# A change to a kernel

A Trainium2 kernel in Tile for eight cores. Each change is traced through the code before it is run; then its result is given, and at the end why.

## The inputs

From the reference program:

~~~python
D_MODEL = 1024
BATCH = 1
SEQ = 512
DEPTH = 2
GRID_W = 64
CTX_LEN = 256
HEAD_DIM = 64
ATTN_W = D_MODEL // 2
N_Q_HEADS = ATTN_W // HEAD_DIM
N_KV_HEADS = max(1, N_Q_HEADS // 4)
GQA_GROUP = N_Q_HEADS // N_KV_HEADS
KV_W = N_KV_HEADS * HEAD_DIM
ROPE_AXIS_DIM = HEAD_DIM // 2
ROPE_THETA = 10000.0
Q_BLOCK = 128
FOURIER_W = D_MODEL // 4
FOURIER_GROUPS = 4
FOURIER_GROUP_DIM = FOURIER_W // FOURIER_GROUPS
HYENA_W = D_MODEL - ATTN_W - FOURIER_W
HYENA_BANDS = 16
HYENA_EMB = 1 + 2 * HYENA_BANDS
HYENA_FILTER_W = 64
HYENA_FAST_DECAY = 0.3
HYENA_SLOW_DECAY = 1.5
HYENA_TARGET = 1e-2
MIX_W = ATTN_W + FOURIER_W + HYENA_W
Q0 = 0
K0 = ATTN_W
V0 = K0 + KV_W
F0 = V0 + KV_W
H0 = F0 + FOURIER_W
IN_W = H0 + 3 * HYENA_W
D_FF = int(math.ceil(8 * D_MODEL / 3 / 128)) * 128
NORM_EPS = 1e-6
kernel_name = 'hybrid_attn_fourier_hyena_dit'
~~~

The reference program's inputs, by name, type and shape, before any split over the cores:

~~~text
x: bfloat16 [1, 512, 1024]
c: bfloat16 [1, 1024]
ctx: bfloat16 [1, 256, 1024]
c_ctx: bfloat16 [1024]
w_mod: bfloat16 [2, 1024, 6144]
b_mod: bfloat16 [2, 6144]
g_pre_mix: bfloat16 [2, 1024]
g_post_mix: bfloat16 [2, 1024]
g_pre_ffn: bfloat16 [2, 1024]
g_post_ffn: bfloat16 [2, 1024]
w_in: bfloat16 [2, 1024, 1792]
g_q: bfloat16 [2, 64]
g_k: bfloat16 [2, 64]
w_fourier: bfloat16 [2, 256, 256]
w_hy_conv: bfloat16 [2, 3, 768]
b_hy_conv: bfloat16 [2, 768]
hy_w1: bfloat16 [2, 33, 64]
hy_b1: bfloat16 [2, 64]
hy_fr1: bfloat16 [2, 64]
hy_w2: bfloat16 [2, 64, 64]
hy_b2: bfloat16 [2, 64]
hy_fr2: bfloat16 [2, 64]
hy_w3: bfloat16 [2, 64, 512]
hy_bias: bfloat16 [2, 256]
w_out: bfloat16 [2, 1024, 1024]
w_up: bfloat16 [2, 1024, 5632]
w_ffn_conv: bfloat16 [2, 3, 5632]
b_ffn_conv: bfloat16 [2, 5632]
w_down: bfloat16 [2, 2816, 1024]
~~~

## The kernel

This version passes the check below. Parts that the changes do not touch are left out, as marked.

~~~python
import math
import ml_dtypes
import numpy as np
from concourse import bass, mybir
from concourse.replica_groups import get_cc_xor_peer_info
F32 = mybir.dt.float32
F16 = mybir.dt.float16
BF16 = mybir.dt.bfloat16
AF = mybir.ActivationFunctionType
OP = mybir.AluOpType
AX = mybir.AxisListType
GROUPS = [list(range(8))]
EPS = 1e-6
def input_shard_spec():
    return {}
def make_constants():
    L = 512
    n = np.arange(L, dtype=np.float64)
    fa = 2 * np.pi * np.outer(n, n + 0.5) / 1024.0
    fd = np.stack([np.cos(fa), -np.sin(fa)], axis=1).reshape(4, 128, 2, L).transpose(1, 0, 2, 3)
    odd = 2 * np.pi * np.outer(n + 0.5, n + 0.5) / 1024.0
    sc = np.stack([np.cos(odd), np.sin(odd)], axis=1)
# ... lines 23 to 66 left out
def kernel(tc, ins, outs):
# ... lines 68 to 72 left out
    V, S, P, T, D = nc.vector, nc.scalar, nc.gpsimd, nc.tensor, nc.sync
# ... lines 74 to 79 left out
    ):
        def mm(name, dtype=F32):
            return ps.tile([128, 512 if dtype == F32 else 1024], dtype, tag="mm", bufs=4, name=name)
        def big(name):
            return ps.tile([128, 1024], F32, tag="big", bufs=2, name=name)
        def warm(n):
            pw = mm("p_warm")
            for _ in range(n):
                T.matmul(pw[:], ones16[:], zeros[:], start=True, stop=True)
        def half(name):
            return ps.tile([128, 512], F32, tag="big", bufs=2, name=name)
        hold = [None]
        box = {}
        def after(token):
            hold[0] = token
        def behind(token, inst):
            if token is not None:
                tc.add_manual_dep(
                    inst.ins,
                    token.ins.name,
                    mybir.DependencyInfo(mybir.DependencyClass.Sync, mybir.DependencyReason.DATA),
                    reason="behind an arrival",
                )
        loaded = [None]
        def load(out, in_, eng=None):
            inst = (eng or D).dma_start(out=out, in_=in_)
            if hold[0] is not None:
                tc.add_manual_dep(
                    inst.ins,
                    hold[0].ins.name,
                    mybir.DependencyInfo(mybir.DependencyClass.Sync, mybir.DependencyReason.DATA),
                    reason="loads leave the queues to the exchange",
                )
            loaded[0] = inst
        def load_wmod(l, c0, c1, tag, bufs):
            w = wts.tile([128, 2048 if tag == "wf" else 8192], BF16, tag=tag, bufs=bufs, name="wmod")
            return w[:, 0 : c1 - c0], ins["w_mod"][l, ds(pid * 128, 128), c0:c1]
        def load_win(l):
            wa = wts.tile([128, 8, 256], BF16, tag="wa", bufs=1, name="wa")
            wh = wts.tile([128, 8, 96], BF16, tag="wh", bufs=1, name="wh")
            return wa, wh
        def start_win(l, w, part=(0, 1)):
            wa, wh = w
            src = ins["w_in"][l, :, :].rearrange("(k p) n -> p k n", p=128)
            if 0 in part:
                load(out=wa[:, :, 0:64], in_=src[:, :, ds(pid * 64, 64)])
                load(out=wa[:, :, 64:128], in_=src[:, :, ds((pid // 4) * 64 + 512, 64)])
                load(out=wa[:, :, 128:192], in_=src[:, :, ds((pid // 4) * 64 + 640, 64)])
                load(out=wa[:, :, 192:256], in_=src[:, :, ds((pid // 2) * 64 + 768, 64)])
            if 1 in part:
                for n in range(3):
                    load(out=wh[:, :, 32 * n : 32 * n + 32], in_=src[:, :, ds(pid * 32 + 1024 + 256 * n, 32)])
        idb = cst.tile([128, 128], BF16, name="idb")
        r0 = cst.tile([2, 128], BF16, name="r0")
        rm = cst.tile([96, 128], BF16, name="rm")
        ra = cst.tile([16, 128], BF16, name="ra")
        rb = cst.tile([48, 128], BF16, name="rb")
        rhy = cst.tile([4, 128], BF16, name="rhy")
        xob = act.tile([96, 1024], BF16, name="xob")
        wma, wma_src = load_wmod(0, 0, 2048, "wf", 1)
        first = cst.tile([1, 2], F32, name="first")
# ... lines 141 to 151 left out
        zt = act.tile([66, 768], F16, name="zt", tag="sq", bufs=1)
        w1b = cst.tile([66, 2, 64], BF16, name="w1b")
# ... lines 154 to 164 left out
        csl = cst.tile([128, 2], F16, name="csl")
# ... lines 166 to 171 left out
        HY = 0
        w2d = cst.tile([128, 128], BF16, name="w2d")
# ... lines 174 to 176 left out
        w3b = cst.tile([128, 2, 32], BF16, name="w3b")
        dec = cst.tile([128, 6, 2, 32], F32, name="dec")
        hyb = cst.tile([128, 2, 32], BF16, name="hyb")
        sc = cst.tile([128, 4, 2, 512], F16, name="sc")
        rope = cst.tile([128, 2, 6, 64], F16, name="rope")
        gqk = cst.tile([128, 2, 2, 64], BF16, name="gqk")
        rh = cst.tile([8, 96], BF16, name="rh")
        cs = cst.tile([128, 4, 2, 512], F16, name="cs")
        fd = wts.tile([128, 4, 2, 512], F16, tag="wu", bufs=1, name="fd")
        ch = cst.tile([128, 32], F16, name="ch")
        rf = cst.tile([16, 352], BF16, name="rf")
        ident = cst.tile([128, 128], F32, name="ident")
        V.tensor_copy(ident[:], idb[:])
        id16 = cst.tile([128, 128], F16, name="id16")
        V.tensor_copy(id16[:], idb[:])
        mhalf = cst.tile([128, 16], F32, name="mhalf")
        V.memset(mhalf[:], -0.5)
        ones16 = cst.tile([128, 128], F16, name="ones16")
        V.memset(ones16[:], 1.0)
        zeros = cst.tile([128, 512], F16, name="zeros")
        V.memset(zeros[:], 0.0)
        eps = cst.tile([128, 1], F32, name="eps")
        V.memset(eps[:], EPS)
        onesb = cst.tile([128, 128], BF16, name="onesb")
        V.memset(onesb[:], 1.0)
        ones32 = cst.tile([96, 128], F32, name="ones32")
        V.memset(ones32[:], 1.0)
        def modulate_start(parts, every, meanwhile=lambda: None):
            p, cols, mine = modulate_mm(parts)
            return modulate_send(parts, every, cols, mine, meanwhile)
        def modulate_mm(parts):
            p = mm("p_mod")
            cols = sum(w.shape[1] // 128 for _, _, w in parts)
            mine = cst.tile([128, 2 * cols], F32, name=f"mine{cols}")
# ... lines 211 to 218 left out
            return p, cols, mine
        def modulate_send(parts, every, cols, mine, meanwhile=lambda: None):
            ef = every[:, :, 0 : 2 * cols]
            with tc.collective(replica_groups=GROUPS, shared_outs=[ef], sems=1) as cc:
                (recv,) = cc.sems
                inc = cc.remote_dma_broadcast_einops(ef, mine[:], remote_sem=recv, repeat="R p f -> S p R f")
                meanwhile()
                box["token"] = cc.wait_inc(recv, inc, acquire=[ef])
            return parts, cols, ef
        def modulate_finish(state):
            parts, cols, ef = state
            res = cst.tile([128, cols, 2], F32, name=f"res{cols}")
# ... lines 231 to 241 left out
        def pre_gain(mod, l, s_sh, gain):
            g = cst.tile([128, 8, 2], F32, name="gsc", tag="gsc", bufs=4)
            gb = gain.unsqueeze(2).to_broadcast([128, 8, 2])
            V.scalar_tensor_tensor(g[:], mod[l, s_sh + 1], 1.0, gb, OP.add, OP.mult)
            return g, mod[l, s_sh]
        def post_gain(mod, l, s, gain):
            g = cst.tile([128, 8, 2], F32, name="gpo", tag="gpo", bufs=4)
            V.tensor_tensor(g[:], mod[l, s], gain.unsqueeze(2).to_broadcast([128, 8, 2]), OP.mult)
            return g
        xc = act.tile([128, 8, 96], F32, name="xc")
        gt = act.tile([128, 3, 8, 96], F16, name="gt")
        P.memset(gt[96:128, 2, :, :], 0.0)
        ssx = cst.tile([128, 96], F32, name="ssx")
        def over_j(ap, nj=8):
            return ap.unsqueeze(1).to_broadcast([128, nj, ap.shape[-1]])
        def side(ap, v, w):
            return ap[:, :, v : v + 1].to_broadcast([128, ap.shape[1], w])
        def col_sum(p1, col, sq, ntk, js=range(8), first=True, last=True):
            for j in js:
                T.matmul(
                    p1[0:ntk, col : col + 1], sq[:, j, 0:ntk], onesb[:, 0:1], start=first and j == js[0], stop=last and j == js[-1]
                )
        def rsqrt(src, ntk, name):
            r = wrk.tile([96, 1], F32, name="r", tag=name)
            box["first"] = V.tensor_scalar(r[0:ntk], src, 1.0 / 1024, EPS, OP.mult, OP.add)
            P.tensor_tensor(r[0:ntk], r[0:ntk], mhalf[0:ntk, 0:1], OP.pow)
            return r
        def spread(r, ntk, name):
            dg = wrk.tile([96, 96], F32, name="dg", tag="dg", bufs=1)
            V.tensor_scalar_mul(dg[0:ntk, 0:ntk], ident[0:ntk, 0:ntk], r[0:ntk])
            p2 = mm(name)
            T.matmul(p2[:, 0:ntk], ones32[0:ntk, :], dg[0:ntk, 0:ntk], start=True, stop=True)
            return p2
        NJ = 6
        def exchange(ox, oc, meanwhile=lambda: None):
            hx = act.tile([128, 8, 512], F16, tag="hx", bufs=1, name="hx")
            hc = act.tile([128, 8, 256], F16, tag="hc", bufs=1, name="hc")
# ... lines 279 to 292 left out
        def gained(pre, ntk):
            g = pre[0]
            xg = act.tile([128, 8, 96], F32, name="xg", tag="xg", bufs=1)
            P.tensor_tensor(xg[:, :, 0:64], xc[:, :, 0:64], side(g, 0, 64), OP.mult)
            if ntk == 96:
                P.tensor_tensor(xg[:, :, 64:96], xc[:, :, 64:96], side(g, 1, 32), OP.mult)
            return xg
        SPLIT = ((0, 5), (5, 8))
        def all_sum(p, sq, ntk, js=range(8), first=True, last=True):
            for j in js:
                T.matmul(p[:, 0:ntk], onesb[:], sq[:, j, 0:ntk], start=first and j == js[0], stop=last and j == js[-1])
        def norm_factor(src, ntk, name):
            r = wrk.tile([128, 96], F32, name="r", tag=name, bufs=1)
            S.activation(r[:, 0:ntk], src, AF.Abs_reciprocal_sqrt, bias=eps[:], scale=1.0 / 1024)
            return r
        def advance(halves, ga, pre, ntk, xg=None, dst=None, table=AF.Silu, meanwhile=lambda: None):
            with tc.manual_schedule(
                engines={mybir.EngineType.DVE, mybir.EngineType.Pool, mybir.EngineType.Activation, mybir.EngineType.PE}
            ):
                return advance_body(halves, ga, pre, ntk, xg, dst, table, meanwhile)
        def advance_body(halves, ga, pre, ntk, xg, dst, table, meanwhile):
            sq = act.tile([128, 8, 96], BF16, name="sqn", tag="sqn")
            m2 = act.tile([128, 8, 96], BF16, name="m2n", tag="m2", bufs=1)
            xm = act.tile([128, 8, 96], BF16, name="xmn", tag="qn", bufs=1)
            m = act.tile([128, 8, 96], F32, name="mres", tag="mres")
# ... lines 318 to 344 left out
            mg = act.tile([128, 8, 96], F32, name="mg", tag="m1", bufs=1)
# ... lines 346 to 349 left out
            t = wrk.tile([128, 96], F32, name="t", tag="tss", bufs=1)
# ... lines 351 to 360 left out
            ox = act.tile([128, 8, 64], F16, name="ox", tag="ox", bufs=1)
# ... lines 362 to 368 left out
            if ntk == 96:
                oc = act.tile([128, 8, 32], F16, name="oc", tag="oc", bufs=1)
# ... lines 371 to 378 left out
            if table is not None:
                touch = cst.tile([1, 1], F32, name="touch", tag="touch", bufs=1)
# ... lines 381 to 384 left out
        def filter_hidden():
            rcb = cst.tile([128, 4], F32, name="rcy")
# ... lines 387 to 389 left out
            fsc = cst.tile([128, 2], F32, name="fsc")
# ... lines 391 to 393 left out
            fsb = cst.tile([128, 2], F32, name="fsb")
# ... lines 395 to 398 left out
            h1 = act.tile([128, 768], F16, name="h1", tag="qn", bufs=1)
            h2 = wrk.tile([128, 768], F16, name="h2", tag="pr")
            w1s = w1b[:].rearrange("e l f -> e (l f)")
            pairs = ((w1s, zt, h1), (w2d[:], h1, h2))
            def hidden_stage(stage):
# ... lines 404 to 407 left out
                t = act.tile([128, 768], F32, name="ft", tag="m1", bufs=1)
                k = act.tile([128, 768], F32, name="fk", tag="m2", bufs=1)
# ... lines 410 to 412 left out
                def last(eng=V):
                    eng.tensor_scalar(k[:], t[:], magic, magic, OP.add, OP.subtract)
                    eng.tensor_tensor(t[:], t[:], k[:], OP.subtract)
                    S.activation(dst[:], t[:], AF.Sin, scale=6.283185)
                return last
            return h2, hidden_stage
        def filter_taps(h2):
            pm = wrk.tile([128, 4, 3, 2, 32], F16, name="pm", tag="ptt")
            snorm = cst.tile([128, 3, 32], F32, name="snorm")
            abs_ = []
            def case_taps(case):
# ... lines 424 to 433 left out
                hd = wrk.tile([128, 4, 2, 32], F32, name="hd", tag="hd", bufs=3)
# ... lines 435 to 440 left out
                ab = wrk.tile([128, 4, 2, 32], F16, name="ab", tag="ab", bufs=3)
# ... lines 442 to 460 left out
        def filter_spectra(pm):
            kr = cst.tile([128, 4, 3, 32], F32, name="kr")
            ki = cst.tile([128, 4, 3, 32], F32, name="ki")
# ... lines 464 to 478 left out
        def spectra_scaled(snorm, kr, ki, pfs):
            sb = snorm[:].rearrange("p a c -> p (a c)").unsqueeze(1).to_broadcast([128, 4, 96])
            for k, pf in zip((kr, ki), pfs):
                V.tensor_tensor(
                    k[:].rearrange("p j a c -> p j (a c)"), pf[:, 0:384].rearrange("p (j f) -> p j f", j=4), sb, OP.mult
                )
            hyb32 = cst.tile([128, 2, 32], F32, name="hyb32")
            P.tensor_scalar(hyb32[:], hyb[:], 1.0 / 32.0, None, OP.mult)
            for case, l in enumerate((0, 1, 0)):
                P.tensor_tensor(
                    kr[:, :, case, :], kr[:, :, case, :], hyb32[:, l, :].unsqueeze(1).to_broadcast([128, 4, 32]), OP.add
                )
        def rope_tables(l, token=None):
            cg = cst.tile([128, 6, 2, 64], F32, name="cg", tag="cg", bufs=1)
            sg = cst.tile([128, 6, 2, 64], F32, name="sg", tag="sg", bufs=1)
# ... lines 494 to 507 left out
        every = act.tile([128, 8, 96], F32, name="everya", tag="gr", bufs=1)
        sq0 = act.tile([128, 8, 96], BF16, name="sqn", tag="sqn")
        ssq0 = cst.tile([96, 1], F32, name="ssq0")
        junk = act.tile([96, 1024], F16, name="junk", tag="qkt", bufs=1)
        rmc = cst.tile([128, 96], F32, name="rmc")
        rca = cst.tile([128, 16], F32, name="rca")
        xg = act.tile([128, 8, 96], F32, name="xg", tag="xg", bufs=1)
        def first_norm():
# ... lines 516 to 523 left out
            xn = act.tile([96, 1024], F16, name="xn", tag="cx", bufs=1)
# ... lines 525 to 555 left out
        ox = act.tile([128, 8, 64], F16, name="ox", tag="ox", bufs=1)
        oc = act.tile([128, 8, 32], F16, name="oc", tag="oc", bufs=1)
        warm(4)
        last = box["stage"](1)
        for v, lo, hi, o, js in (
            (0, 0, 64, ox, slice(0, 4)),
            (0, 0, 64, ox, slice(4, 8)),
            (1, 64, 96, oc, slice(0, 8)),
        ):
# ... lines 565 to 569 left out
        hx, hc = exchange(ox, oc, lambda: box.update(rope=rope_tables(0)))
        cg, sg = box["rope"]
        def first_squares():
            S.activation(sq0[:], xc[:], AF.Square)
            p2 = mm("p_st")
            all_sum(p2, sq0, 96)
            S.copy(ssx[:], p2[:, 0:96])
        warm(8)
        def all_taps():
            taps, case_taps = filter_taps(box["h2"])
            for case in range(3):
                case_taps(case)
            box["taps"] = taps
        startup.__exit__(None, None, None)
        def load_wout(l):
            wo = wts.tile([128, 8, 1024], BF16, tag="wo", bufs=1, name="wo")
            wf = wts.tile([128, 2, 1024], BF16, tag="wf", bufs=1, name="wf")
            return wo, wf
        def start_wf(l, w):
            wo, wf = w
            load(out=wf[:], in_=ins["w_out"][l, 512:768, :].rearrange("(t p) n -> p t n", p=128))
        def start_wout(l, w):
            wo, wf = w
            load(out=wo[0:64, :, :], in_=ins["w_out"][l, 0:512, :].rearrange("(s p) n -> p s n", p=64))
            load(out=wo[96:128, :, 0:256], in_=ins["w_fourier"][l, :, :].rearrange("(r k) n -> k r n", k=32))
            load(out=wo[64:96, :, :], in_=ins["w_out"][l, 768:1024, :].rearrange("(s p) n -> p s n", p=32))
        def load_wup(l):
            return wts.tile([128, 8, 2, 352], BF16, tag="wu", bufs=1, name="wu")
        def start_wup(l, wu):
            src = ins["w_up"][l, :, :].rearrange("(k p) n -> p k n", p=128)
            for gv in range(2):
                load(out=wu[:, :, gv, :], in_=src[:, :, ds(pid * 352 + gv * 2816, 352)])
        def load_wdown(l, i, part=(0, 8), wd=None):
            m = 128 if i < 2 else 96
            if wd is None:
                wd = wts.tile([128, 8, 1024], BF16, tag="wd", bufs=3, name="wd")
            rows = ins["w_down"][l, :, :].rearrange("(r q) n -> q r n", q=352)
            rs = slice(*part)
            load(out=wd[0:m, rs, :], in_=rows[128 * i : 128 * i + m, rs, :])
            return wd
# ... lines 610 to 612 left out
        load(out=hyb[:], in_=ins["hy_bias"][:, ds(pid * 32, 32)].partition_broadcast(128))
        w_out = [load_wout(0), None]
        load(out=fd[:], in_=const["fd"][:, :, :, :])
        load(out=sc[:], in_=const["sc"][:, :, :, :])
# ... lines 617 to 619 left out
        load(out=wmb, in_=wmb_src)
        for n, name in enumerate(("g_post_mix", "g_pre_ffn", "g_post_ffn")):
            load(out=rb[16 * n : 16 * n + 16, :], in_=ins[name][:, :].rearrange("l (j p) -> (l j) p", p=128))
        for gv in range(2):
# ... lines 624 to 630 left out
        start_wout(0, w_out[0])
        w_up = [load_wup(0), None]
        w_down = [[load_wdown(0, 0, (0, 4))], []]
        def alltoall(dst, src):
            with tc.collective(replica_groups=GROUPS, shared_outs=[dst], sems=1) as cc:
                (recv,) = cc.sems
                inc = cc.remote_dma_broadcast_einops(dst, src, remote_sem=recv, rearrange="R p S f -> S p R f")
                box["token"] = cc.wait_inc(recv, inc, acquire=[dst])
        def mixer(*args):
            with tc.manual_schedule(
                engines={mybir.EngineType.PE, mybir.EngineType.DVE, mybir.EngineType.Activation, mybir.EngineType.Pool}
            ):
                return mixer_body(*args)
        def mixer_body(l, hx, hc, cg, sg):
            wa, wh = w_in[l]
            ntk = 96 if l == 0 else 64
            nw = 2 if l == 0 else 1
            mix = act.tile([128, 8, ntk], F16, name="mix", tag="mix", bufs=1)
            def tok(t, j):
                if t < 4:
                    return hx[:, j, 128 * t : 128 * t + 128]
                return hc[:, j, 128 * (t - 4) : 128 * (t - 3)]
            vf = act.tile([128, 6, 128], F16, name="vf", tag="vf", bufs=1)
            qk = act.tile([128, 6, 2, 64], F16, name="qk", tag="qk", bufs=1)
            live = {}
            def project(b):
                full = l == 0 or b < 2
                q0 = 0 if full else 1
                nq = 2 - q0
                c0, c1 = (0, 256) if full else (64, 192)
                pa = mm("p_a")
                for j0 in (0, 4):
                    for u in range(2):
                        for j in range(j0, j0 + 4):
                            T.matmul(
                                pa[:, 256 * u + c0 : 256 * u + c1],
# ... lines 667 to 670 left out
                            )
                pv = pa[:].rearrange("p (u c) -> p u c", u=2)
                bs = slice(2 * b, 2 * b + 2)
                sq = wrk.tile([128, 2, nq, 64], F32, name="sq", tag="sqq")
                S.activation(sq[:], pv[:, :, c0:128].rearrange("p u (q d) -> p u q d", d=64), AF.Square)
                S.copy(vf[:, bs, 0 : c1 - 128], pv[:, :, 128:c1])
                ssq = wrk.tile([128, 2 * nq], F32, name="ssq", tag="ssq")
                V.tensor_reduce(ssq[:], sq[:].rearrange("p t q d -> p (t q) d"), AX.X, OP.add)
                S.activation(ssq[:], ssq[:], AF.Abs_reciprocal_sqrt, bias=eps[:], scale=1.0 / 64)
                live[b] = ssq, q0, nq, pv
            def rotate(b):
                ssq, q0, nq, pv = live[b]
                bs = slice(2 * b, 2 * b + 2)
                pq = pv[:, :, 64 * q0 : 128].rearrange("p u (q d) -> p u q d", d=64)
                m1 = wrk.tile([128, 2, nq, 64], F32, name="m1", tag="m1q")
                m2 = wrk.tile([128, 2, nq, 64], F32, name="m2", tag="m2q")
                V.tensor_tensor(m1[:], pq, cg[:, bs, q0:2, :], OP.mult)
                qh = pv[:, :, 64 * q0 : 128].rearrange("p u (a h d) -> p u a h d", h=2, d=16)
                shv = sg[:, bs, q0:2, :].rearrange("p u q (a h d) -> p u (q a) h d", a=2, h=2)
                mh = m2[:].rearrange("p u q (a h d) -> p u (q a) h d", a=2, h=2)
                for h in range(2):
                    V.tensor_tensor(mh[:, :, :, h, :], qh[:, :, :, 1 - h, :], shv[:, :, :, h, :], OP.mult)
                (P if b < 2 else V).tensor_tensor(m1[:], m1[:], m2[:], OP.add)
                live[b] = ssq, q0, nq, m1
            def scale(b):
                ssq, q0, nq, m1 = live.pop(b)
                V.tensor_tensor(
                    qk[:, 2 * b : 2 * b + 2, q0:2, :],
                    m1[:],
                    ssq[:].rearrange("p (t q) -> p t q", q=nq).unsqueeze(3).to_broadcast([128, 2, nq, 64]),
                    OP.mult,
                )
            cx = act.tile([96, 512], F32, name="cx", tag="cx", bufs=1)
            cc_ = act.tile([96, 256], F32, name="cc_", tag="cc_", bufs=1)
            u16 = act.tile([32, 768], F16, name="u16", tag="u16", bufs=1)
            phs = {}
            HW = ((cx, 512, 0, hx), (cc_, 256, 512, hc))
            def hyena_in(w):
                dst, n, off, src = HW[w]
                ph = mm("p_h")
                for j in range(8):
                    T.matmul(ph[0:96, 0:n], wh[:, j, :], src[:, j, :], start=j == 0, stop=j == 7)
                phs[w] = ph
                S.activation(dst[:], ph[0:96, 0:n], AF.Identity, bias=hw[3], scale=hw[1])
            def hyena_conv(w, part):
                dst, n, off, src = HW[w]
                pt = phs[w][0:96, 0:n]
                if part == 0:
                    V.scalar_tensor_tensor(dst[:, 1:n], pt[:, 0 : n - 1], hw[0], dst[:, 1:n], OP.mult, OP.add)
                else:
                    V.scalar_tensor_tensor(dst[:, 0 : n - 1], pt[:, 1:n], hw[2], dst[:, 0 : n - 1], OP.mult, OP.add)
            def hyena_gate(w):
                dst, n, off, src = HW[w]
                V.tensor_tensor(u16[:, off : off + n], dst[32:64, :], dst[64:96, :], OP.mult)
            qkt = act.tile([64, 2, 768], F16, name="qkt", tag="qkt", bufs=1)
            def heads_x():
                for q in (1, 0):
                    pt = mm("p_qkt", F16)
                    for t in range(4):
                        T.transpose(pt[0:64, 128 * t : 128 * t + 128], qk[:, t, q, :], id16[:])
                    if q == 1:
                        V.tensor_copy(qkt[:, q, 0:512], pt[0:64, 0:512])
                    else:
                        S.copy(qkt[:, q, 0:512], pt[0:64, 0:512])
            def heads_ctx():
                pt = mm("p_qkc", F16)
                q0 = l
                for q in range(q0, 2):
                    for t in range(2):
                        T.transpose(pt[0:64, 256 * q + 128 * t : 256 * q + 128 * t + 128], qk[:, 4 + t, q, :], id16[:])
                V.tensor_copy(
                    qkt[:, q0:2, 512:768], pt[0:64, 256 * q0 : 512].rearrange("p (q t) -> p q t", t=256)
                )
            o16 = act.tile([128, 6, 64], F16, name="o16", tag="o16", bufs=1)
            def scores(t):
                wid = 768 if t < 4 else 256
                pss = big("p_s")
                qt = qkt[:, 0, 128 * t : 128 * t + 128]
                if t < 4:
                    T.matmul(pss[:, 0:512], qt, qkt[:, 1, 0:512], start=True, stop=True)
                    T.matmul(pss[:, 512:768], qt, qkt[:, 1, 512:768], start=True, stop=True)
                else:
                    T.matmul(pss[:, 0:256], qt, qkt[:, 1, 512:768], start=True, stop=True)
                mx = wrk.tile([128, 1], F32, name="mx", tag="mx", bufs=3)
                V.reduce_max(mx[:], pss[:, 0:wid], axis=AX.X)
                V.tensor_scalar_mul(mx[:], mx[:], -0.125)
                pr = wrk.tile([128, 768], F16, name="pr", tag="pr")
                sm = wrk.tile([128, 1], F32, name="sm", tag="sm", bufs=3)
                S.activation(pr[:, 0:wid], pss[:, 0:wid], AF.Exp, bias=mx[:], scale=0.125, accum_out=sm[:])
                live[t] = pr, sm
            def flip(t, eng):
                pr, sm = live[t]
                n = 6 if t < 4 else 2
                ppt = mm("p_pt", F16)
                for i in range(n):
                    T.transpose(ppt[:, 128 * i : 128 * i + 128], pr[:, 128 * i : 128 * i + 128], id16[:])
                ptt = wrk.tile([128, 768], F16, name="ptt", tag="ptt")
                if eng is V:
                    V.tensor_copy(ptt[:, 0 : 128 * n], ppt[:, 0 : 128 * n])
                else:
                    S.copy(ptt[:, 0 : 128 * n], ppt[:, 0 : 128 * n])
                live[t] = ptt, sm
            def weigh(t):
                ptt, sm = live.pop(t)
                chunks = range(6) if t < 4 else range(4, 6)
                V.reciprocal(sm[:], sm[:])
                po = mm("p_o")
                for n, c in enumerate(chunks):
                    T.matmul(
                        po[:, 0:64], ptt[:, 128 * n : 128 * n + 128], vf[:, c, 0:64], start=n == 0, stop=n == len(chunks) - 1
                    )
                V.tensor_scalar_mul(o16[:, t, :], po[:, 0:64], sm[:])
            def attn_out(w):
                t0, ntl = ((0, 4), (4, 2))[w]
                lo, hi = ((0, 64), (64, 96))[w]
                pt = mm("p_ot", F16)
                for t in range(ntl):
                    T.transpose(pt[0:64, 128 * t : 128 * t + 128], o16[:, t0 + t, :], id16[:])
                V.tensor_copy(mix[0:64, :, lo:hi], pt[0:64, 0 : 128 * ntl].rearrange("p (r t) -> p r t", r=8))
            ut = act.tile([128, 4, 2, 32], F16, name="ut", tag="ut", bufs=1)
            def hyena_turn():
                pu = mm("p_ut", F16)
                for t in range(6 if l == 0 else 4):
                    T.transpose(pu[:, 32 * t : 32 * t + 32], u16[:, 128 * t : 128 * t + 128], id16[0:32, 0:32])
                V.tensor_copy(ut[:, :, 0, :], pu[:, 0:128].rearrange("p (t c) -> p t c", c=32))
                if l == 0:
                    V.tensor_copy(ut[:, 0:2, 1, :], pu[:, 128:192].rearrange("p (t c) -> p t c", c=32))
            def hyena_forward():
                pd = mm("p_dft")
                for j in range(4):
                    for q in range(2):
                        col = 128 * j + 64 * q
                        for t in range(4):
                            w = 2 if (t < 2 and l == 0) else 1
                            T.matmul(
                                pd[:, col : col + 32 * w],
# ... lines 807 to 812 left out
            def hyena_middle(pd):
                kr, ki, _ = box["spectra"]
                ab = act.tile([128, 4, 2, 2, 32], F16, name="yab", tag="yab", bufs=1)
                t1 = act.tile([128, 4, 2, 2, 32], F32, name="t1", tag="m1", bufs=1)
                t2 = act.tile([128, 4, 2, 2, 32], F32, name="t2", tag="m2", bufs=1)
                pdv = pd[:].rearrange("p (j q w c) -> p j q w c", j=4, q=2, w=2)
                for w in range(nw):
# ... lines 820 to 827 left out
                    V.scalar_tensor_tensor(t2[:, :, 1, w, :], pdv[:, :, 0, w, :], -1.0, ki[:, :, case, :], OP.mult, OP.mult)
                    P.tensor_tensor(ab[:, :, :, w, :], t1[:, :, :, w, :], t2[:, :, :, w, :], OP.add)
                return ab
            def hyena_back(ab, w):
                n = (512, 256)[w]
                py = mm("p_y")
                for j in range(4):
                    for q in range(2):
                        T.matmul(
                            py[64:96, 0:n],
                            ab[:, j, q, w, :],
                            sc[:, j, q, 0:n],
                            start=j == 0 and q == 0,
                            stop=j == 3 and q == 1,
                        )
                dst = (cx, cc_)[w]
                lo, hi = ((0, 64), (64, 96))[w]
                V.scalar_tensor_tensor(
                    mix[64:96, :, lo:hi],
                    py[64:96, 0:n].rearrange("p (r t) -> p r t", r=8),
                    1.0 / 16.0,
                    dst[0:32, :].rearrange("p (r t) -> p r t", r=8),
                    OP.mult,
                    OP.mult,
                )
            gg = act.tile([128, 768], F16, name="gg", tag="gg", bufs=1)
            def fourier_in(w):
                n = (512, 256)[w]
                t0, ntl = ((0, 4), (4, 2))[w]
                pg = mm("p_g")
                for q in range(2):
                    for t in range(ntl):
                        rhs = cs[:, t, q, :] if w == 0 else cs[:, t, q, 0:512:2]
                        T.matmul(pg[64 * q : 64 * q + 64, 0:n], vf[:, t0 + t, 64:128], rhs, start=t == 0, stop=t == ntl - 1)
                S.activation(gg[:, 512 * w : 512 * w + n], pg[:, 0:n], AF.Copy, scale=1.0 / math.sqrt(n))
            def fourier_out(w):
                n = (512, 256)[w]
                pq = mm("p_fy")
                T.matmul(pq[96:128, 0:n], ch[:], gg[:, 512 * w : 512 * w + n], start=True, stop=True)
                lo, hi = ((0, 64), (64, 96))[w]
                S.copy(mix[96:128, :, lo:hi], pq[96:128, 0:n].rearrange("p (r t) -> p r t", r=8))
            touch = cst.tile([1, 1], F32, name="touch", tag="touch", bufs=1)
            if l == 0:
# ... lines 871 to 873 left out
                rch = cst.tile([96, 8], F32, name="rch")
                p = mm("p_rh", BF16)
                T.transpose(p[0:96, 0:8], rh[:], idb[0:8, 0:8])
                V.tensor_copy(rch[:], p[0:96, 0:8])
                box["rch"] = rch
                hw = [rch[:, 3 * l + n : 3 * l + n + 1] for n in range(3)] + [rch[:, 6 + l : 7 + l]]
                project(1)
                scale(0)
                rotate(1)
                project(2)
                S.activation(touch[:], zeros[0:1, 0:1], AF.Exp)
                scale(1)
                rotate(2)
                hyena_in(0)
                heads_x()
                filter_norms(box["taps"])
                scale(2)
                hyena_in(1)
                heads_ctx()
# ... lines 893 to 895 left out
                hyena_conv(0, 1)
                warm(2)
                flip(0, S)
                scores(2)
# ... lines 900 to 902 left out
                hyena_conv(1, 1)
                box["spectra"] = filter_spectra(box["taps"][0])
                weigh(0)
                hyena_gate(0)
                hyena_gate(1)
                weigh(1)
                spectra_scaled(box["taps"][1], *box["spectra"])
                flip(2, S)
                scores(4)
# ... lines 912 to 922 left out
                first_squares()
                warm(1)
                flip(4, V)
                attn_out(0)
                weigh(4)
                fourier_out(0)
                warm(2)
                flip(5, V)
                hyena_back(ab, 0)
# ... lines 932 to 936 left out
                fourier_out(1)
                warm(4)
                fill_conv()
            else:
                rch = box["rch"]
                hw = [rch[:, 3 * l + n : 3 * l + n + 1] for n in range(3)] + [rch[:, 6 + l : 7 + l]]
                project(0)
                rotate(0)
                project(1)
                scale(0)
                rotate(1)
                project(2)
                S.activation(touch[:], zeros[0:1, 0:1], AF.Exp)
                scale(1)
                rotate(2)
                hyena_in(0)
                heads_x()
                scale(2)
                fourier_in(0)
                heads_ctx()
# ... lines 957 to 961 left out
                hyena_gate(0)
                warm(2)
                flip(0, V)
                scores(2)
# ... lines 966 to 969 left out
                pd = hyena_forward()
                warm(2)
                weigh(1)
                ab = hyena_middle(pd)
                flip(2, V)
                warm(2)
                weigh(2)
                hyena_back(ab, 0)
                flip(3, S)
                warm(2)
                weigh(3)
                warm(1)
                attn_out(0)
            rec = act.tile([128, 8, ntk], F16, name="mixr", tag="mixr", bufs=1)
            alltoall(rec[:], mix[:])
            S.activation(touch[:], mix[0:1, 0, 0:1], AF.Abs_reciprocal_sqrt)
            if l == 0:
                fill_gains()
            else:
                box["xg"] = gained(box[1][2], 64)
            warm(3 if l == 0 else 7)
            wo, wf = w_out[l]
            pf = mm("p_ff")
# ... lines 993 to 1001 left out
            ff = act.tile([128, 2, ntk], F16, name="ff", tag="u16", bufs=1)
            S.copy(ff[:].rearrange("p t n -> p (t n)"), pf[:, 0 : 2 * ntk])
            pb = [half("p_mix"), half("p_mix")]
            for a, (j0, j1) in enumerate(SPLIT):
                for j in range(j0, j1):
                    for r in range(8):
                        T.matmul(
                            pb[a][:, ntk * (j - j0) : ntk * (j - j0 + 1)],
                            wo[0:96, r, 128 * j : 128 * j + 128],
                            rec[0:96, r, :],
                            start=j == j0 and r == 0,
                            stop=False,
                        )
                for j in range(j0, j1):
                    for t in range(2):
                        T.matmul(
                            pb[a][:, ntk * (j - j0) : ntk * (j - j0 + 1)],
                            wf[:, t, 128 * j : 128 * j + 128],
                            ff[:, t, :],
                            start=False,
                            stop=j == j1 - 1 and t == 1,
                        )
            return pb
        def ffn(*args):
            with tc.manual_schedule(
                engines={mybir.EngineType.PE, mybir.EngineType.DVE, mybir.EngineType.Activation, mybir.EngineType.Pool}
            ):
                return ffn_body(*args)
        def ffn_body(l, hx, hc, fill):
            wu, wd = w_up[l], w_down[l]
            ntk = 96 if l == 0 else 64
            fcn = [0]
            rec = act.tile([128, 3, 8, ntk], F16, name="gr", tag="gr", bufs=1)
            pb = [half("p_dn"), half("p_dn")]
            def up(i):
                m = 128 if i < 2 else 96
                for n, lo, hi, src in ((512, 0, 64, hx), (256, 64, 96, hc))[: 2 if l == 0 else 1]:
                    cv = []
                    pus = [mm("p_u"), mm("p_u")]
                    for j0, j1 in ((0, 4), (4, 8)) if i == 0 and lo == 0 else ((0, 8),):
                        for gv in range(2):
                            for j in range(j0, j1):
                                T.matmul(
                                    pus[gv][0:m, 0:n],
                                    wu[:, j, gv, 128 * i : 128 * i + m],
                                    src[:, j, :],
                                    start=j == 0,
                                    stop=j == 7,
                                )
                    for gv in range(2):
                        c = act.tile([128, 512], F32, name="fc", tag=("qn", "m1", "m2", "sq")[fcn[0] % 4], bufs=1)
                        fcn[0] += 1
                        k0 = 6 * gv + 3 * l
                        kb = 12 + 2 * gv + l
                        S.activation(
                            c[0:m, 0:n],
                            pus[gv][0:m, 0:n],
                            AF.Identity,
                            bias=rcf[0:m, i, kb : kb + 1],
                            scale=rcf[0:m, i, k0 + 1 : k0 + 2],
                        )
                        cv.append(c)
                    for gv in range(2):
                        k0 = 6 * gv + 3 * l
                        c = cv[gv][0:m, 0:n]
                        pu = pus[gv][0:m, 0:n]
                        w0, w2 = rcf[0:m, i, k0 : k0 + 1], rcf[0:m, i, k0 + 2 : k0 + 3]
                        V.scalar_tensor_tensor(c[:, 1:n], pu[:, 0 : n - 1], w0, c[:, 1:n], OP.mult, OP.add)
                        V.scalar_tensor_tensor(c[:, 0 : n - 1], pu[:, 1:n], w2, c[:, 0 : n - 1], OP.mult, OP.add)
                        if gv == 0:
                            S.activation(c, c, AF.Silu)
                    V.tensor_tensor(
                        gt[0:m, i, :, lo:hi],
                        cv[0][0:m, 0:n].rearrange("p (r t) -> p r t", r=8),
                        cv[1][0:m, 0:n].rearrange("p (r t) -> p r t", r=8),
                        OP.mult,
                    )
            def down(i):
                m = 128 if i < 2 else 96
                for j in range(8):
                    a = int(j >= SPLIT[1][0])
                    o = ntk * (j - SPLIT[a][0])
                    for r in range(8):
                        T.matmul(
                            pb[a][:, o : o + ntk],
                            wd[i][0:m, r, 128 * j : 128 * j + 128],
                            rec[0:m, i, r, :],
                            start=i == 0 and r == 0 and j == SPLIT[a][0],
                            stop=i == 2 and r == 7 and j == SPLIT[a][1] - 1,
                        )
            fill(0)
            if l == 0:
                after(box["token"])
                wd.append(load_wdown(0, 1))
                wd.append(load_wdown(0, 2))
            up(0)
            alltoall(rec[:, 0], gt[:, 0, :, 0:ntk])
            up(1)
            alltoall(rec[:, 1], gt[:, 1, :, 0:ntk])
            fill(1)
            up(2)
            alltoall(rec[:, 2], gt[:, 2, :, 0:ntk])
            touch = cst.tile([1, 1], F32, name="touch", tag="touch", bufs=1)
            S.activation(touch[:], gt[0:1, 2, 7, ntk - 1 : ntk], AF.Abs_reciprocal_sqrt)
            for i in range(3):
                down(i)
            return pb
        def fill_mod():
            p = mm("p_rb_", BF16)
            T.transpose(p[:, 0:48], rb[:], idb[0:48, 0:48])
            rcb = cst.tile([128, 48], F32, name="rcb")
            V.tensor_copy(rcb[:], p[:, 0:48])
            box["rcb"] = rcb
            box["p_mod"] = modulate_mm([(0, 2, wmb)])
        def fill_mod1():
            box["p_mod1"] = modulate_mm([(1, 0, wmb1)])
        def send_mod():
            _, cols, mine = box["p_mod"]
            every = act.tile([128, 8, 96], F32, name="everyb", tag="sq", bufs=1)
            box["mod"] = modulate_send([(0, 2, wmb)], every, cols, mine)
        def send_mod1():
            _, cols, mine = box["p_mod1"]
            every = act.tile([128, 8, 96], F32, name="every1", tag="gr", bufs=1)
            box["mod1"] = modulate_send([(1, 0, wmb1)], every, cols, mine)
        def fill_gains():
            rcb = box["rcb"]
            mod = modulate_finish(box["mod"])
            box[0] = [
                None,
                post_gain(mod, 0, 2, rcb[:, 0:8]),
                pre_gain(mod, 0, 3, rcb[:, 16:24]),
                post_gain(mod, 0, 5, rcb[:, 32:40]),
            ]
            box["xg"] = gained(box[0][2], 96)
        def fill_conv():
            p = mm("p_rf", BF16)
            rcf = cst.tile([128, 3, 16], F32, name="rcf")
            for i in range(3):
                m = 128 if i < 2 else 96
                T.transpose(p[0:m, 16 * i : 16 * i + 16], rf[:, 128 * i : 128 * i + m], idb[0:16, 0:16])
            for i in range(3):
                m = 128 if i < 2 else 96
                V.tensor_copy(rcf[0:m, i, :], p[0:m, 16 * i : 16 * i + 16])
            box["rcf"] = rcf
        spectra = []
        pb = mixer(0, hx, hc, cg, sg)
        rcf = box["rcf"]
        after(box["token"])
        start_wup(0, w_up[0])
        load_wdown(0, 0, (4, 8), w_down[0][0])
        hx, hc = advance(pb, box[0][1], box[0][2], 96, box["xg"])
        cg, sg = box["rope"]
        def fill_ffn(step):
            if step == 0:
                send_mod1()
                return
            rcb = box["rcb"]
            mod = modulate_finish(box["mod1"])
            box[1] = [
                pre_gain(mod, 1, 0, rca[:, 8:16]),
                post_gain(mod, 1, 2, rcb[:, 8:16]),
                pre_gain(mod, 1, 3, rcb[:, 24:32]),
                post_gain(mod, 1, 5, rcb[:, 40:48]),
            ]
            box["xg"] = gained(box[1][0], 96)
        pb = ffn(0, hx, hc, fill_ffn)
        after(box["token"])
        w_in[1] = load_win(1)
        w_out[1] = load_wout(1)
        start_wf(1, w_out[1])
        start_win(1, w_in[1])
        hx, hc = advance(pb, box[0][3], box[1][0], 96, box["xg"], table=None)
        after(box["token"])
        start_wout(1, w_out[1])
        w_up[1] = load_wup(1)
        start_wup(1, w_up[1])
        w_down[1].append(load_wdown(1, 0))
        pb = mixer(1, hx, hc, cg, sg)
        after(box["token"])
        w_down[1].append(load_wdown(1, 1))
        hx, hc = advance(pb, box[1][1], box[1][2], 64, box["xg"])
        after(box["token"])
        w_down[1].append(load_wdown(1, 2))
        pb = ffn(1, hx, hc, lambda step: None)
        yt = act.tile([128, 8, 64], BF16, name="yt")
        advance(pb, box[1][3], None, 64, dst=yt)
        yb = act.tile([64, 1024], BF16, name="yb", tag="xob")
        py = mm("p_out", BF16)
        yall = w_out[1][0][0:64]
        for a in range(2):
            for j in range(4 * a, 4 * a + 4):
                T.transpose(py[0:64, 128 * j : 128 * j + 128], yt[:, j, :], idb[:])
            (V.tensor_copy if a else S.copy)(yb[:, 512 * a : 512 * a + 512], py[0:64, 512 * a : 512 * a + 512])
        parts = [yall[:, :, 512 * a : 512 * a + 512] for a in range(2)]
        with tc.collective(replica_groups=GROUPS, shared_outs=parts, sems=2) as cc:
            for arm in tc.SwitchCoreId([mybir.EngineType.Pool]):
                me = arm.logical % 8
                for a in range(2):
                    if me:
                        to = get_cc_xor_peer_info(arm.logical % 128, me, node_id_4=arm.node_id_4)
                        cc.remote_dma(
                            parts[a][:, me, :],
                            yb[:, 512 * a : 512 * a + 512],
                            remote_sem=cc.sems[a],
                            pid=to.peer_pid,
                            routing_id=to.peer_routing_id,
                            dma_engine_mask=to.peer_dma_mask,
                        )
                if not me:
                    cc.wait_entry_barrier(synchronizes=parts)
                    for a in range(2):
                        inc = sum(
                            get_cc_xor_peer_info(arm.logical % 128 + r, r, node_id_4=arm.node_id_4).peer_dma_mask.bit_count()
                            for r in range(1, 8)
                        )
                        cc.wait_inc(cc.sems[a], inc, acquire=[parts[a]])
        for a in range(2):
            cols = slice(512 * a, 512 * a + 512)
            D.dma_start(out=out[0, 0:64, cols], in_=yb[:, cols])
        for a in range(2):
            cols = slice(512 * a, 512 * a + 512)
            D.dma_start(out=out[0, 64:512, cols].rearrange("(r p) c -> p r c", p=64), in_=parts[a][:, 1:8, :])
~~~

## The check

Each version is built for the chip and then run in the instruction-level simulator with its race detector on. The run must end, and the outputs must be finite and agree with the reference within bounds. A version can fail by a data race, a semaphore race, a deadlock, NaN or inf, wrong values, a read of memory that it has not written, or a refusal by the build. The simulator fills memory that was never written with NaN and refuses most reads of bytes that still belong to an earlier tile. Tile gives a tile its slot at its first write; tiles of one tag take their slots in the order in which the code first writes them, while other ready work may be reordered; a deadlock over slots is found when the kernel is built.

## Change 1, to the kernel above

~~~diff
--- before.py
+++ after.py
@@ -1090,6 +1090,12 @@
                             stop=i == 2 and r == 7 and j == SPLIT[a][1] - 1,
                         )
             fill(0)
+            if l == 1:
+                hi = act.tile([128, 8, 64], BF16, name="hi", tag="sqn")
+                lo = act.tile([128, 8, 64], BF16, name="lo", tag="qk", bufs=1)
+                S.copy(hi[:], xc[:, :, 0:64])
+                P.tensor_tensor(lo[:], xc[:, :, 0:64], hi[:], OP.subtract)
+                box["hi"], box["lo"] = hi, lo
             if l == 0:
                 after(box["token"])
                 wd.append(load_wdown(0, 1))
@@ -1103,8 +1109,11 @@
             alltoall(rec[:, 2], gt[:, 2, :, 0:ntk])
             touch = cst.tile([1, 1], F32, name="touch", tag="touch", bufs=1)
             S.activation(touch[:], gt[0:1, 2, 7, ntk - 1 : ntk], AF.Abs_reciprocal_sqrt)
-            for i in range(3):
-                down(i)
+            down(0)
+            down(1)
+            if l == 1:
+                last_rows()
+            down(2)
             return pb
         def fill_mod():
             p = mm("p_rb_", BF16)
@@ -1143,7 +1152,16 @@
                 m = 128 if i < 2 else 96
                 V.tensor_copy(rcf[0:m, i, :], p[0:m, 16 * i : 16 * i + 16])
             box["rcf"] = rcf
-        spectra = []
+        def last_rows():
+            xt = act.tile([64, 1024], F32, name="xt", tag="hc", bufs=1)
+            for a in range(2):
+                px = mm("p_xr")
+                for j in range(4 * a, 4 * a + 4):
+                    o = px[0:64, 128 * (j - 4 * a) : 128 * (j - 4 * a) + 128]
+                    T.matmul(o, box["hi"][:, j, :], idb[:], start=j == 4 * a, stop=False)
+                    T.matmul(o, box["lo"][:, j, :], idb[:], start=False, stop=j == 4 * a + 3)
+                S.copy(xt[:, 512 * a : 512 * a + 512], px[0:64, 0:512])
+            box["xt"] = xt
         pb = mixer(0, hx, hc, cg, sg)
         rcf = box["rcf"]
         after(box["token"])
@@ -1183,15 +1201,32 @@
         after(box["token"])
         w_down[1].append(load_wdown(1, 2))
         pb = ffn(1, hx, hc, lambda step: None)
-        yt = act.tile([128, 8, 64], BF16, name="yt")
-        advance(pb, box[1][3], None, 64, dst=yt)
         yb = act.tile([64, 1024], BF16, name="yb", tag="xob")
-        py = mm("p_out", BF16)
+        with tc.manual_schedule(
+            engines={mybir.EngineType.DVE, mybir.EngineType.Activation, mybir.EngineType.PE}
+        ):
+            sq = act.tile([128, 8, 64], BF16, name="sqy", tag="u16", bufs=1)
+            my = act.tile([128, 8, 64], BF16, name="my", tag="ox", bufs=1)
+            p1 = mm("p_st")
+            for a, (j0, j1) in enumerate(SPLIT):
+                pv = pb[a][:, 0 : (j1 - j0) * 64].rearrange("p (j t) -> p j t", t=64)
+                js = slice(j0, j1)
+                S.activation(sq[:, js], pv, AF.Square)
+                V.tensor_tensor(my[:, js], pv, side(box[1][3][:, js], 0, 64), OP.mult)
+            pys = [mm("p_y0", BF16), mm("p_y1", BF16)]
+            def turn(js):
+                for j in js:
+                    T.transpose(pys[j // 4][0:64, 128 * (j % 4) : 128 * (j % 4) + 128], my[:, j, :], idb[:])
+            warm(1)
+            turn(range(0, 4))
+            col_sum(p1, 0, sq, 64)
+            turn(range(4, 8))
+            rc = wrk.tile([64, 1], F32, name="rc", tag="rc", bufs=1)
+            S.activation(rc[:], p1[0:64, 0:1], AF.Abs_reciprocal_sqrt, bias=eps[0:64], scale=1.0 / 1024)
+            for a in range(2):
+                cols = slice(512 * a, 512 * a + 512)
+                V.scalar_tensor_tensor(yb[:, cols], pys[a][0:64, 0:512], rc[:], box["xt"][:, cols], OP.mult, OP.add)
         yall = w_out[1][0][0:64]
-        for a in range(2):
-            for j in range(4 * a, 4 * a + 4):
-                T.transpose(py[0:64, 128 * j : 128 * j + 128], yt[:, j, :], idb[:])
-            (V.tensor_copy if a else S.copy)(yb[:, 512 * a : 512 * a + 512], py[0:64, 512 * a : 512 * a + 512])
         parts = [yall[:, :, 512 * a : 512 * a + 512] for a in range(2)]
         with tc.collective(replica_groups=GROUPS, shared_outs=parts, sems=2) as cc:
             for arm in tc.SwitchCoreId([mybir.EngineType.Pool]):
~~~

### Trace

1. The hunks, in the diff's order.
 - `ffn_body`, l == 1: `hi` (BF16 [128,8,64], tag "sqn") and `lo` (BF16 [128,8,64], tag "qk", bufs=1), filled from `xc[:, :, 0:64]` on ScalarE and GpSimd and stored in `box`.
 - `down` is unrolled, with `last_rows()` between `down(1)` and `down(2)` when l == 1.
 - `spectra = []` goes. `last_rows` is defined: `xt` (F32 [64,1024], tag "hc"), two "mm" PSUM tiles, 16 matmuls, two ScalarE copies.
 - The last `advance(..., dst=yt)` goes, with `yt`, `py` and their transposes. In their place: `sqy` (tag "u16"), `my` (tag "ox"), `p_st`, `p_y0`, `p_y1`, one `p_warm`, `rc` (tag "rc"), and two VectorE writes of `yb`.
 - The collective and the output DMAs stay.

2. Names. `last_rows` is bound in `kernel` before `mixer(0, ...)` runs, so it exists when `ffn(1, ...)` calls it. `hi` and `lo` become locals of `ffn_body`; `up` binds its own in `for n, lo, hi, src in`, so its slices stay 0..64. The printed code uses `box["spectra"]`, never the bare list. Names close.

3. `S.copy(hi[:], xc[:, :, 0:64])`, then `P.tensor_tensor(lo[:], xc[:, :, 0:64], hi[:], OP.subtract)`. All operands are in SBUF, so GpSimd may take them. `lo` covers all 8 × 64 columns and so does `hi`. Is `xc` the current residual here? The third `advance` (ntk 64) precedes and no printed line writes `xc` afterwards. How `advance_body` writes it is left out, but the removed last `advance` received only `pb`, a gain and `dst`, with no `xg`, so its residual had to come from state such as `xc`. On the printed lines the operand is the right one, and Tile orders the read behind the earlier writers.

4. Slots for these two. The "qk" slot is 6·2·64·2 = 1536 B per partition and `lo` needs 1024. Its former holder, layer 1's `qk`, was last read by the transposes in `heads_x` and `heads_ctx`. "sqn" is 8·96·2 = 1536 B against 1024. Is there a later "qk" or "sqn" tile that could block on `hi` or `lo`? After `ffn(1)` neither tag is requested in the new ending, and both tiles are read by PE before it. No cycle arises.

5. `last_rows`, a = 0. j = 0: `o = px[0:64, 0:128]`; the stationary `hi[:, 0, :]` is [128,64] and the moving `idb` is [128,128], so the output [64,128] is hi transposed. start=True, then `lo` with start=False adds. j = 1: columns 128..255, start=False. Would that add onto stale data? The Trainium skill's PSUM page states that the first matmul clears the bits of the whole 2 KiB bank over the quadrants written; later columns find clear bits and overwrite, then `lo` accumulates. j = 3: columns 384..511, stop on `lo`. a = 1: j = 4 starts at column 0 of another tile, j = 7 ends at 511. All write partitions 0..63, so the same two quadrants. The values are hi + lo, about 16 significant bits of the fp32 residual.

6. `px` between open groups. `down` accumulates in `pb`, tag "big", with start only at i == 0; `px` is in tag "mm", in other banks. The start of `px` therefore clears nothing of `pb`, and `down(2)` goes on adding. PE order is kept by the manual schedule.

7. `xt` in the "hc" slot: `hc` is 8·256·2 = 4096 B and `xt` is 1024·4 = 4096 B, so it fits exactly. Could a peer still write `hc` there? `hc` is a remote landing buffer. Layer 1's `mixer` reads the context that the second `advance` exchanged, in `project(2)` through `tok`, so its arrival is past before those reads. In the third `advance`, ntk == 64 creates no `oc`, and `ffn(1)` takes only the first entry of `((512, ...hx), (256, ...hc))`. The lines of `exchange` are left out, so how it treats an absent `oc` is not shown; with no `oc` there is nothing for a peer to send. No exchange follows. `xt` is wholly written: two copies of [64,512].

8. The ending's SBUF tiles. `sqy` takes 1024 B in "u16" (1536 B), whose last holder `ff` was read by the `wf` matmuls. `my` takes 1024 B in "ox" (1024 B). The last `ox` was the source of the third `advance`'s exchange; is the send finished before VectorE writes `my`? The reuse waits on the release of `ox`, which depends on all its accessors, the send included. That send cannot wait on `my`, so this is an ordering and no cycle. `rc` is four bytes per partition, while `yt` (1024 B) is gone.

9. Reads of `pb`. For a = 0, `pv` is columns 0..319 as 5 × 64; for a = 1, 0..191 as 3 × 64. `down` wrote `o = 64 * (j - SPLIT[a][0])`, the same layout. ScalarE's Square and VectorE's multiply both read one bank. The skill's PSUM page counts read against read as a collision; Tile serializes same-bank accesses of two engines within a tensor, and the manual schedule fixes only queue order. `side(box[1][3][:, js], 0, 64)` yields [128,5,64] and [128,3,64], matching. "gpo" has four slots and four `post_gain` calls are made, so this gain is alive.

10. PSUM slots in the ending, by first write: `p_warm`, `p_y0`, `p_st`, `p_y1`, four slots of "mm". Their predecessors are `px` and the `p_u` tiles, whose readers come earlier on ScalarE and VectorE. `p_warm` has no reader and blocks none. Each BF16 tile is 1024·2 = 2 KiB, one bank.

11. `turn`: j = 0 writes `pys[0][0:64, 0:128]`, j = 3 ends at 512, j = 4 restarts in `pys[1]`, j = 7 ends at 512. Output dtype equals `my`'s dtype, runs are even and aligned, and `my[:, 4, :]` spans a SPLIT boundary with no gap because `js` 0..4 and 5..7 cover 8. `col_sum(p1, 0, sq, 64)` writes [64,1], start at j = 0 and stop at j = 7, alone in its bank: the sum over 1024 channels for each token.

12. `rc` = 1/sqrt(sum/1024 + eps) with `eps[0:64]` written at the start. Then `yb = pys·rc + xt`: one PSUM input, one SBUF input, an fp32 [64,1] scalar, all at partition 0, so the two-PSUM-input rule is kept. It is gain × normed branch + residual. Rounding `my` to BF16 costs about 2^-9 of the branch, comparable to the final BF16 output. Mixed BF16/fp32 streams are converted per element.

13. Waits removed with the last `advance`. Nothing later read what it produced except `yt`. Its table was Silu by default; the new ending needs `Abs_reciprocal_sqrt`, whose loads are placed before the activation. The collective on `parts` still follows the `yb` writes by data dependence, and `yall`'s old readers are layer 1's `wo` matmuls. The narrower engine list omits Pool, which has no compute there.

14. Weighing. No certain fault was found. The riskiest new access is `xt` in the remotely written "hc" slot, closed by layer 1's waited exchange and by `if ntk == 96:` before `oc`. Residual risk lies in the left-out `exchange` and `advance_body`. The forecast is that the version passes.

Verdict before the run: it passes the check (chance of passing: 82 in 100).

### Result

The version passed the check.

## Why change 1 passed

A near version deadlocked:

~~~text
concourse.bass_interp.DeadlockException: Deadlock detected!
Tile fc_2379 (needed by I-2380, InstActivation from kernel.py::1056) is waiting for a slot of tag 'm2' of pool 'act' (bufs=1); all of that tag's slots are held by lo_2326.
If the tiles on a line above must be live at the same time, raise bufs= for their tag or give some of them another tag.
Core 0, ins I-2382, InstActivation from kernel.py::1056 deadlocked waiting for instruction I-2380, InstActivation from kernel.py::1056 to start in instruction I-2382
Core 0, ins I-2383, InstTensorScalarPtr from kernel.py::1069 deadlocked waiting for instruction I-2380, InstActivation from kernel.py::1056 to complete in instruction I-2383
[cut]
~~~

From that version to this one:

~~~diff
--- before.py
+++ after.py
@@ -1093,5 +1093,5 @@
             if l == 1:
                 hi = act.tile([128, 8, 64], BF16, name="hi", tag="sqn")
-                lo = act.tile([128, 8, 64], BF16, name="lo", tag="m2", bufs=1)
+                lo = act.tile([128, 8, 64], BF16, name="lo", tag="qk", bufs=1)
                 S.copy(hi[:], xc[:, :, 0:64])
                 P.tensor_tensor(lo[:], xc[:, :, 0:64], hi[:], OP.subtract)
~~~

The easiest place to break was the slot that `lo` holds across `ffn_body`. `lo` is written before `up(0)` and last read by the matmuls of `last_rows()`, after `down(1)`. In between, `up` takes `fc` tiles with `tag=("qn", "m1", "m2", "sq")[fcn[0] % 4]`. At l == 1 each of the three calls takes two: `qn`, `m1`; `m2`, `sq`; `qn`, `m1`. Neither `qk` nor `sqn` is among them, so `tag="qk"` keeps `lo`, and `tag="sqn"` keeps `hi`, clear of every tile needed before `last_rows()`.

The near version gave `lo` the tag `m2`. The message names both tiles: `fc_2379` waits for the only `m2` slot, held by `lo_2326`. By the count this is the first `fc` of `up(1)`, the only `fc` that takes `m2` at l == 1, where alone `lo` exists. Its result feeds `gt[:, 1]`, then `rec[:, 1]`, then `down(1)`, which precedes `last_rows()` on PE under the manual schedule. So `lo` could not be released until the tile waiting for its slot had been used.

The rule, from the message and the tag lines: with `bufs=1`, a tile written while an older one of its tag is live waits for that one's last reader, which must not depend on the waiter.

On a chip. No chip run of this version is shown, and a pass in the simulator leaves that open.

The trace in hindsight. Step 4 decided it, but only in part: it looked for later holders of `qk` and `sqn` "After `ffn(1)`" and never listed the tags that `up` takes while `lo` is live. Those are `qn`, `m1`, `m2`, `sq`, so its "No cycle arises" holds.

One false step, 11: "`my[:, 4, :]` spans a SPLIT boundary". `SPLIT = ((0, 5), (5, 8))` puts j = 4 wholly in the first part; the boundary is between 4 and 5. Its conclusion stands.

Steps 3, 7 and 13 rested on left-out lines of `advance_body` or `exchange`. The pass settles, for the check, the doubts about `xc` as the residual and `xt` in the `hc` slot.

To carry over. When a tile is made to live across a stage in a `bufs=1` tag, list every tag that stage requests, computed tags included, and check that no waiter for that slot must run before the tile's last reader.
